# A change to a kernel

A Trainium2 kernel in raw Bass. Each change is traced through the code before it is run; then its result is given, and at the end why.

## The inputs

From the reference program:

~~~python
D_MODEL = 1024
BATCH = 1
SEQ = 1024
DEPTH = 1
PLE_DIM = 256
MLA_HEADS = 4
QK_NOPE_DIM = 128
QK_ROPE_DIM = 64
QK_HEAD_DIM = QK_NOPE_DIM + QK_ROPE_DIM
V_HEAD_DIM = 128
Q_LORA_RANK = 256
KV_LORA_RANK = 128
ROPE_THETA = 10000.0
MLA_WIDTH = MLA_HEADS * V_HEAD_DIM
Q_BLOCK = 128
MLSTM_HEADS = 4
MLSTM_HEAD_DIM = 128
MLSTM_WIDTH = MLSTM_HEADS * MLSTM_HEAD_DIM
CONV_WIDTH = 4
CHUNK = 64
D_MIX = MLA_WIDTH + MLSTM_WIDTH
IN_SIZES = (Q_LORA_RANK, KV_LORA_RANK, QK_ROPE_DIM, MLSTM_WIDTH, MLSTM_WIDTH, MLSTM_WIDTH, MLSTM_WIDTH, MLSTM_HEADS, MLSTM_HEADS)
D_IN = sum(IN_SIZES)
D_FF = ((8 * D_MODEL + 3 * 256 - 1) // (3 * 256)) * 256
EPS = 1e-6
N_MIXERS = 2
POOL_EXPAND = 2
D_POOL = POOL_EXPAND * D_MODEL
POOL_WINDOWS = (2, 4, 8, 16)
N_POOL_GROUPS = len(POOL_WINDOWS)
POOL_GROUP = D_POOL // N_POOL_GROUPS
HEAD_DIM = 64
N_HEADS = D_MODEL // HEAD_DIM
N_KV = 4
HPG = N_HEADS // N_KV
D_ATT = N_HEADS * HEAD_DIM
D_KV = N_KV * HEAD_DIM
N_BRANCH = 3
def setup_inputs(seed=0):
    out = dict(first_inputs(seed))
    for name, value in second_inputs(seed + 1).items():
        if name != "x":
            out[name + "_2"] = value
    return out
def setup_inputs(seed=0):
    import zlib
    import numpy as np
    out = dict(_drawn_inputs(seed))
    spreads = {}
    factors = {'q_norm': 5.979,
     'kv_norm': 3.629,
     'conv_b': 18.407,
     'gate_bias_i': 200.0,
     'ln_g_2': 21.896,
     'ln_b_2': 22.506,
     'pool_scale_2': 73.297,
     'mlstm_norm': 7.061}
    for name, (base, spread) in spreads.items():
        noise = np.random.default_rng([zlib.crc32(name.encode()), seed]).standard_normal(out[name].shape)
        drawn = base * np.exp(spread * noise) if base else spread * noise
        out[name] = __import__('jax').numpy.asarray(drawn.astype(out[name].dtype))
    for name, factor in factors.items():
        out[name] = (out[name] * factor).astype(out[name].dtype)
    return out
~~~

## The kernel

This version passes the check below. Parts that the changes do not touch are left out, as marked.

~~~python
from contextlib import ExitStack
import concourse.bass as bass
from concourse import mybir
F32 = mybir.dt.float32
F32R = mybir.dt.float32r
I32 = mybir.dt.int32
ACT = mybir.ActivationFunctionType
ALU = mybir.AluOpType
AX = mybir.AxisListType
P = 128
S = 1024
D = 1024
HALF = 512
TB = S // P
# ... lines 15 to 27 left out
MH_SCALE = 128.0 ** -0.5
# ... lines 29 to 57 left out
def build(nc, a, out):
    ctx = ExitStack()
    with ctx:
# ... lines 61 to 188 left out
        vo = at("vo", [P, TB, P + 1], O1)
# ... lines 190 to 192 left out
        e_buf, d_t, inter, s_t, q_in, k_w = (
            at(name, [P, 2, P], O2 + 544 + KB * j)
            for j, name in enumerate(("e_buf", "d_t", "inter", "s_t", "q_in", "k_w")))
# ... lines 196 to 274 left out
        ps = ctx.enter_context(nc.psum_tensor("ps", [P, 8, HALF], F32))
# ... lines 276 to 312 left out
        st_full, mk_full, e_ready, dt_ready, ib_ready, st_ready, mk_nat, kw_ready, qin_ready = map(sem, (
            "st_full", "mk_full", "e_ready", "dt_ready", "ib_ready", "st_ready", "mk_nat", "kw_ready", "qin_ready"))
        num_full, num_taken, cn_full, cn_done = map(sem, (
            "num_full", "num_taken", "cn_full", "cn_done"))
# ... lines 317 to 515 left out
        def sp_program(sp):
# ... lines 517 to 640 left out
            for h in range(HEADS - 1):
                sp.wait_ge(up_full, FULL_HEAD[h])
                head_weights(h + 1)
                sp.wait_ge(dt_ready, 8 * h + 8)
# ... lines 645 to 871 left out
        def pool_program(pool):
# ... lines 873 to 921 left out
            def chunk_exponents(h, i):
                if i == 0:
                    pool.wait_ge(head_g, 48 * h + 48)
                if i >= 2:
                    pool.wait_ge(dt_ready, 8 * h + i - 1)
                g.tensor_tensor(e_buf[:, i % 2, :], r_b[:, i * P:(i + 1) * P], causal_t[:], ALU.add).then_inc(e_ready, 1)
            def carried_queries(h, i):
                pool.wait_ge(ib_ready, 8 * h + i + 1)
                if i >= 2:
                    pool.wait_ge(num_full, 8 * h + i - 1)
                g.tensor_tensor(q_in[:, i % 2, :], m_queries(h)[:, i * P:(i + 1) * P], inter[:, i % 2, :],
                                ALU.mult).then_inc(qin_ready, 1)
# ... lines 934 to 1130 left out
        def pe_program(pe):
            mm, tr = nc.tensor.matmul, nc.tensor.transpose
# ... lines 1133 to 1135 left out
            def three(out_ap, terms, start=True, stop=True, onto=False):
                n = 3 * len(terms)
                j = 0
                for lh, ll, rh, rl in terms:
                    for l, r in ((lh, rh), (lh, rl), (ll, rh)):
                        last = mm(out_ap, l, r, start=(start and j == 0), stop=(stop and j == n - 1), skip_group_check=onto)
# ... lines 1142 to 1164 left out
            for _ in range(15):
                mm(ps[:, 0, 0:P], ones[:], ones[:], start=True, stop=True)
# ... lines 1167 to 1169 left out
            for _ in range(6):
                mm(ps[:, 0, 0:P], ones[:], ones[:], start=True, stop=True)
            QUARTER = S // 4
            def spread_columns(q):
# ... lines 1174 to 1177 left out
                mm(ps[:, SPREAD_BANK, 0:QUARTER], ones[:], spread[:, cs], start=True, stop=True).then_inc(gain_spread, 1)
            def first_terms(ks):
                for k in ks:
                    if k % 2 == 0:
                        pe.wait_ge(rows_split, k // 2 + 1)
                    for m in range(2):
                        w_h = wcols(0, k, m)[0]
                        mm(quarter_out(0, m), w_h, u_hi[:, k, 0:QUARTER], start=(k == 0), stop=False)
                        mm(quarter_out(0, m), w_h, u_lo[:, k, 0:QUARTER], start=False, stop=False)
            def first_low_terms(ks):
                for k in ks:
                    for m in range(2):
                        mm(quarter_out(0, m), wcols(0, k, m)[1], u_hi[:, k, 0:QUARTER], start=False, stop=(k == KD - 1))
            def in_quarter(q, spread_at=None):
                ts = slice(q * QUARTER, (q + 1) * QUARTER)
                for k in range(KD):
                    if k % 2 == 0:
                        pe.wait_ge(rows_split, 4 * q + k // 2 + 1)
                    for m in range(2):
                        w_h, w_l = wcols(0, k, m)
                        mm(quarter_out(q, m), w_h, u_hi[:, k, ts], start=(k == 0), stop=False)
                        mm(quarter_out(q, m), w_h, u_lo[:, k, ts], start=False, stop=False)
                        last = mm(quarter_out(q, m), w_l, u_hi[:, k, ts], start=False, stop=(k == KD - 1))
# ... lines 1201 to 1231 left out
            for j in range(4):
                cs = slice((j % 2) * HALF, (j % 2 + 1) * HALF)
                mm(ps[:, j, :], ones_r[:], sq_hi[:, j // 2, cs], start=True, stop=False)
                mm(ps[:, j, :], ones_r[:], sq_lo[:, j // 2, cs], start=False, stop=True).then_inc(in_full, 1)
# ... lines 1236 to 1277 left out
                        pe.wait_ge(up_taken, TAKEN_V[n])
                    latent_rows(ps[:, n, :], wqn_hi, wqn_lo, slice(0, NOPE), n).then_inc(up_full, 1)
            def up_rotary(pair, n, parts=(0, 1)):
                if 0 in parts:
                    pe.wait_ge(heads_split, SPLIT_HEAD[pair] if pair else 1)
                if pair == 0:
                    pe.wait_ge(c11_ready, IN_QUADS - 1)
                    pe.wait_ge(quad_summed, 4 * (IN_QUADS - 1))
                elif 0 in parts:
                    pe.wait_ge(probs_done, 8 * n + 7)
                else:
                    pe.wait_ge(st_ready, 8 * n + 8)
                for e in parts:
                    latent_rows(ps[:, turned_bank(pair, n, e), :], wqr_hi, wqr_lo, slice(P * e, P * e + P), n).then_inc(up_full, 1)
            def up_keys(h):
                for n in range(2):
                    if h == 0:
                        pe.wait_ge(up_taken, TAKEN_V[2 + n])
                    elif n == 0:
                        pe.wait_ge(num_taken, 8 * h)
                        pe.wait_ge(cn_done, 7 * h)
                    elif KEY_BANK[h][n] == 4:
                        pe.wait_ge(o_taken, 8 * h)
                    ts = slice(n * HALF, (n + 1) * HALF)
                    three(ps[:, KEY_BANK[h][n], :], [(wk_hi[:], wk_lo[:], c_kv_hi[:, ts], c_kv_lo[:, ts])]).then_inc(up_full, 1)
            def chunk_rows(h):
                if h == HEADS - 1:
                    pe.wait_ge(heads_split, LAST_ROWS)
                else:
                    pe.wait_ge(mqkv_ready, 1)
                pe.wait_ge(up_split, 4 * h + 2)
                for t in range(TB - 1):
                    last = tr(ps[:, t // 4, (t % 4) * P:(t % 4 + 1) * P], m_keys(h)[:, t * P:(t + 1) * P], ident[:])
                    if t in (3, TB - 2):
                        last.then_inc(mk_full, 1)
            def head_rows(h, banks):
                pe.wait_ge(hs_ready, h + 1)
                for t in range(TB):
                    last = tr(ps[:, banks[t // 4], (t % 4) * P:(t % 4 + 1) * P], h_nat[:, t, 0:P], ident[:])
                    if t % 4 == 3:
                        last.then_inc(ht_full, 1)
            def scores(h, s):
                i = Q_ORDER[s]
                blk, o = slice(i * P, (i + 1) * P), score_bank(i)
                if s >= 2 and h == HEADS - 1:
                    pe.wait_ge(p_ready, probs_scaled(h, s - 2))
                elif s >= 2:
                    pe.wait_ge(probs_done, 8 * h + s - 1)
                edge = HALF - o % HALF
                for c0, c1 in ((0, min(edge, (i + 1) * P)), (edge, (i + 1) * P)):
                    if c0 >= c1:
                        continue
                    cs = slice(c0, c1)
                    passes = ((q_n_hi[:, blk], k_n_hi[:, cs]), (q_n_hi[:, blk], k_n_lo[:, cs]), (q_n_lo[:, blk], k_n_hi[:, cs]),
                              (q_stack[:, blk], k_pe_hi[:, cs]), (q_stack[:, blk], k_pe_lo[h % 2][:, cs]))
                    for j, (q, k) in enumerate(passes):
                        last = mm(psf[:, o + c0:o + c1], q, k, start=(j == 0), stop=(j == 4))
                    if i == TB - 1 and c0 == 0 and h < HEADS - 1:
                        last.then_inc(s_half, 1)
                last.then_inc(s_full, 1)
            def probs_transposed(h, s):
                n = Q_ORDER[s] + 1
                pe.wait_ge(p_ready, probs_scaled(h, s) - s % 2)
                if s == 0:
                    pe.wait_ge(dve_head, h + 1)
                else:
                    pe.wait_ge(pt_taken, 8 * h + s)
                for j in range(n):
                    if s % 2 and j == n // 2:
                        pe.wait_ge(p_ready, probs_scaled(h, s))
                    last = tr(psf[:, 1024 + j * P:1024 + (j + 1) * P],
                              probs[:, s % 2, j * P:(j + 1) * P], ident[:])
                last.then_inc(pt_full, 1)
            def values(h, s):
                i = Q_ORDER[s]
                pe.wait_ge(pt_taken, 8 * h + s + 1)
                if s >= 1:
                    pe.wait_ge(o_taken, 8 * h + s)
                for j in range(i + 1):
                    last = mm(ps[:, 4, 0:P], v_rows(h, j), probs_t[:, j, :], start=(j == 0), stop=(j == i))
# ... lines 1358 to 1377 stand in the diff
                pe.wait_ge(up_split, 4 * h + 4)
                pe.wait_ge(qp_ready, TURN_LOW[h] - (h == HEADS - 1))
                if h in (1, 2):
                    pe.wait_ge(qp_ready, TURN_READ[1, h - 1])
                chunk_scores(h, 0)
                scores(h, 0)
                pe.wait_ge(mk_nat, 2 * h + 2)
                if h == HEADS - 1:
                    pe.wait_ge(up_taken, TAKEN_HEAD[h])
                    pe.wait_ge(qp_ready, TURN_LOW[h])
                for s in range(TB):
                    if s + 1 < TB:
                        scores(h, s + 1)
                    if 1 <= s < TB - 1:
                        values(h, s - 1)
                    if s == 0:
# ... lines 1394 to 1404 stand in the diff
            up_rotary(0, 1)
            all_values()
            up_queries(0)
            up_keys(0)
            chunk_rows(0)
            pe.wait_ge(kpe_split, US_ROWS + 2)
            for h in range(HEADS - 1):
                head_steps(h)
                if h < 2:
                    up_rotary(1, h, (1,))
                    probs_transposed(h, TB - 1)
                    up_queries(h + 1)
                    values(h, TB - 1)
                    up_keys(h + 1)
                else:
                    up_queries(h + 1)
                    probs_transposed(h, TB - 1)
                    up_keys(h + 1)
                    values(h, TB - 1)
                chunk_rows(h + 1)
                pe.wait_ge(pt_taken, 8 * h + 8)
                head_rows(h, (2, 3))
            head_steps(HEADS - 1)
            probs_transposed(HEADS - 1, TB - 1)
            def f_transposed(t):
                pe.wait_ge(rows_ready, 8 + t + 1)
                if t >= 2:
                    pe.wait_ge(rows_split, 16 + 2 * t - 2)
                for k in range(KD):
                    b = 4 + 2 * (t % 2) + k // 4
                    last = tr(ps[:, b, (k % 4) * P:(k % 4 + 1) * P], f_blk[:, k * P:(k + 1) * P], ident[:])
                    if k % 4 == 3:
                        last.then_inc(rows_full, 1)
            def mixed(t, e):
                pe.wait_ge(msplit_ready, msplit_at(t, e))
                for k in range(4 * e, 4 * e + 4):
                    s = slot_of[k // 2]
                    for n in range(2):
                        o, c = ps[:, 2 * (t % 2) + n, :], (k % 2) * 1024 + n * HALF
                        l_hi, l_lo = mix_hi[t % 2][:, k, :], mix_lo[t % 2][:, k, :]
                        mm(o, l_hi, w_hi[s][:, c:c + HALF], start=(k == 0), stop=False)
                        mm(o, l_hi, w_lo[s][:, c:c + HALF], start=False, stop=False)
                        last = mm(o, l_lo, w_hi[s][:, c:c + HALF], start=False, stop=(k == 7))
                        if k == 7:
                            last.then_inc(mix_full, 1)
                    if t == TB - 1 and k in (1, 3):
                        last.then_inc(mix_used, 1)
            tile_ready(T_OUT + 1)
            mixed(0, 0)
            values(HEADS - 1, TB - 1)
            head_rows(HEADS - 1, (5, 6))
            mixed(1, 0)
            tile_ready(T_OUT + 3)
            mixed(0, 1)
            mixed(1, 1)
            for t in range(2, TB):
                pe.wait_ge(mix_taken, t - 1)
                mixed(t, 0)
                if t == 2:
                    f_transposed(0)
                mixed(t, 1)
                f_transposed(t - 1)
            def gate_block(b, k0=0, k1=KD):
                c, n = b % 2, b // 2
                terms = []
                for k in range(k0, k1):
                    w_h, w_l = ring[2 * c + k // 4]
                    f_h, f_l = f_part[k // 4][n]
                    cs = slice((k % 4) * P, (k % 4 + 1) * P)
                    terms.append((w_h[:, cs], w_l[:, cs], f_h[:, k % 4, :], f_l[:, k % 4, :]))
                last = three(ps[:, b, :], terms, start=(k0 == 0), stop=(k1 == KD))
                if k1 == KD:
                    last.then_inc(std_full, 1)
            factors = (f_part[0][0], f_sum[1], f_sum[0], f_sum[2], f_part[1][0], f_part[1][1], f_sum[3])
            def quad(q, bank0, factors, order=ORDER, sums=None, at=0):
                for i, o in enumerate(order):
                    pe.wait_ge(w_split, IN_BLOCKS + blocks_split(q) + at + i + 1)
                    if sums:
                        sums(o)
                    if o >= 4:
# ... lines 1485 to 1648 left out
            for g in range(GROUPS):
# ... lines 1650 to 1652 left out
                for k in range(4):
                    pe.wait_ge(parted[k // 2], T_POOL + g + 1)
                    pe.wait_ge(pm_split, 4 * g + k + 1)
                    for m in range(4):
# ... lines 1657 to 1660 left out
                        mm(ps[:, m, :], w_hi[1][:, c:c + P], x_h, start=(k == 0), stop=False)
                        mm(ps[:, m, :], w_hi[1][:, c:c + P], x_l, start=False, stop=False)
                        last = mm(ps[:, m, :], w_lo[1][:, c:c + P], x_h, start=False, stop=(k == 3))
# ... lines 1664 to 1700 left out
        def act_program(act):
# ... lines 1702 to 1880 left out
            def copy_values(h):
                if h:
                    act.wait_ge(num_full, 8 * h)
                else:
                    act.wait_ge(v_in, 16)
                f(vo[:, :, 0:P], m_v[:, :, h * P:(h + 1) * P], ACT.Copy).then_inc(mqkv_ready, 1)
# ... lines 1887 to 1905 left out
            def take_chunk_rows(h):
                for j in range(2):
                    n = 4 - j
                    act.wait_ge(mk_full, 2 * h + j + 1)
                    f(k_nat[:, 4 * j:4 * j + n, :], ps[:, j, 0:n * P].rearrange("p (t n) -> p t n", t=n),
                      ACT.Copy, scale=MH_SCALE).then_inc(mk_nat, 1)
# ... lines 1912 to 1922 left out
            def chunk_weights(h, i):
# ... lines 1924 to 1926 left out
                f(d_t[:, i % 2, :], e_buf[:, i % 2, :], ACT.Exp, bias=u_col[:, i:i + 1]).then_inc(dt_ready, 1)
                f(inter[:, i % 2, :], r_b[:, i * P:(i + 1) * P], ACT.Exp, bias=m_prev[:, i:i + 1]).then_inc(ib_ready, 1)
            def row_squares(h, i):
                act.wait_ge(num_taken, 8 * h + i + 1)
                return f(sink[:], h_nat[:, i, 0:P], ACT.Square, accum_out=var8[:, i:i + 1])
            def head_steps(h):
                for s in range(TB):
                    w, i = s % 2, Q_ORDER[s]
                    if s < TB - 1:
                        act.wait_ge(dt_ready, 8 * h + s + 1)
# ... lines 1937 to 1940 left out
                        f(k_w[:, w, :], k_nat[:, s, :], ACT.Copy, scale=d_t[:, w, P - 1:P]).then_inc(kw_ready, 1)
# ... lines 1942 to 1977 left out
            for h in range(HEADS - 1):
# ... lines 1979 to 1983 left out
                if h == HEADS - 2:
# ... lines 1985 to 1993 left out
                    act.wait_ge(qin_ready, 7 * h + 7)
# ... lines 1995 to 2007 left out
                act.wait_ge(qin_ready, 7 * h + 7)
# ... lines 2009 to 2327 left out
        def dve_program(dve):
# ... lines 2329 to 2529 left out
                    dst = [mix[:, 6 + b % 2, half(b // 2)] for b in range(4)]
                if q:
                    iq_sums(q + 1)
                dve.wait_ge(prod_full, 7 * q + 2)
                dve.wait_ge(prod_copied, 3 * q + 1)
                if q:
                    dve.wait_ge(quad_summed, 4 * q)
                v.tensor_tensor(iq_copy[:, 3, :], iq_copy[:, 0, :], ps[:, b0 + 1, :], ALU.add).then_inc(quad_summed, 1)
                if convs:
                    conv(2 * q - 1)
                if q == IN_QUADS - 1:
                    latent_q_parts()
                dve.wait_ge(prod_copied, 3 * q + 3)
                own.do(dve, v.tensor_tensor(iq_copy[:, 1, :], iq_copy[:, 1, :], iq_copy[:, 2, :], ALU.add))
                dve.wait_ge(quad_summed, 4 * q + 1)
                if q == 0:
                    for t in (6, 7):
                        dve.wait_ge(rows_in[t], 32)
                elif convs:
                    dve.wait_ge(conv_done, 2 * q - 1)
                v.tensor_tensor(dst[3], iq_copy[:, 3, :], iq_copy[:, 1, :], ALU.add).then_inc(quad_summed, 1)
                if convs:
                    conv(2 * q - 2)
                    dve.wait_ge(conv_done, 2 * q)
                if q == IN_QUADS - 1:
                    latent_kv_parts()
                for j, b in enumerate((2, 1)):
                    dve.wait_ge(prod_full, 7 * q + 6 + j)
                    v.tensor_tensor(dst[b], iq_copy[:, 3, :], ps[:, b0 + 2 + j, :], ALU.add).then_inc(quad_summed, 1)
            dve.wait_ge(prod_full, IN_BLOCKS)
            v.memset(vo[:, :, P:P + 1], 1.0).then_inc(dve_head, 1)
            def turned_rows(pair, n):
                return q_turned[n if pair == 0 else 0][:]
            def turn_queries(pair, n):
                if pair:
                    dve.wait_ge(qp_ready, TURN_READ[pair, n] - 1)
                dve.wait_ge(up_full, FULL_TURN[pair, n])
                own.mark(v.scalar_tensor_tensor(q_pe[:, half(n)], ps[:, turned_bank(pair, n, 0), :], QK_SCALE, rot[:, half(n)],
                                                ALU.mult, ALU.mult))
                v.scalar_tensor_tensor(turned_rows(pair, n), ps[:, turned_bank(pair, n, 1), :], QK_SCALE, rot_swapped[:, half(n)],
                                       ALU.mult, ALU.mult).then_inc(qp_ready, 1)
            def sum_turned(pair, n):
                own.wait(dve)
                dve.wait_ge(qp_ready, TURN_READ[pair, n])
                v.tensor_tensor(q_pe[:, half(n)], q_pe[:, half(n)], turned_rows(pair, n), ALU.add).then_inc(qp_ready, 1)
            def turned_low(h, n):
                here, there = (PAIR_B, PAIR_A) if h % 2 else (PAIR_A, PAIR_B)
                dve.wait_ge(up_taken, TAKEN_TURN[h][n])
                v.tensor_tensor(q_stack[there, half(n)], q_pe[here, half(n)], q_stack[here, half(n)].bitcast(F32),
                                ALU.subtract).then_inc(qp_ready, 1)
            def split_query(h, n):
                dve.wait_ge(up_taken, TAKEN_Q[h] + n + 1)
                v.scalar_tensor_tensor(q_n_lo[:, half(n)], ps[:, n, :], QK_SCALE, q_n_hi[:, half(n)].bitcast(F32),
                                       ALU.mult, ALU.subtract).then_inc(up_split, 1)
            def split_keys(h):
                for n in range(2):
                    dve.wait_ge(up_taken, TAKEN_K[h] + n + 1)
                    v.tensor_tensor(k_n_lo[:, half(n)], ps[:, KEY_BANK[h][n], :], k_n_hi[:, half(n)].bitcast(F32),
                                    ALU.subtract).then_inc(up_split, 1)
            def split_mix(t, e):
                k, rows = slice(4 * e, 4 * e + 4), mix[:, :, t * P:(t + 1) * P]
                if t >= 2 and e == 0:
                    dve.wait_ge(mix_full, 2 * t - 2)
                own.do(dve, v.tensor_copy(mix_hi[t % 2][:, k, :], rows[:, k, :]))
                v.tensor_tensor(mix_lo[t % 2][:, k, :], rows[:, k, :], mix_hi[t % 2][:, k, :].bitcast(F32),
                                ALU.subtract).then_inc(msplit_ready, 1)
            def mask_block(i):
                block = psf[:, score_bank(i) + i * P:score_bank(i) + (i + 1) * P]
                own.do(dve, v.tensor_tensor(block, block, causal_r[:].bitcast(F32), ALU.add))
            def row_maxima(h, s):
                i = Q_ORDER[s]
                o = score_bank(i)
                if i == TB - 1 and h < HEADS - 1:
                    dve.wait_ge(s_half, h + 1)
                    own.mark(v.tensor_reduce(half_max[:, 0:1], psf[:, o:o + HALF], AX.X, ALU.max, negate=True))
                    dve.wait_ge(s_full, 8 * h + s + 1)
                    mask_block(i)
                    own.do(dve, v.tensor_reduce(half_max[:, 1:2], psf[:, o + HALF:o + (i + 1) * P], AX.X, ALU.max, negate=True))
                    v.tensor_tensor(neg_max[:, i:i + 1], half_max[:, 0:1], half_max[:, 1:2], ALU.min).then_inc(nm_ready, 1)
                    return
# ... lines 2610 to 2615 stand in the diff
                    wide = (i + 1) * P
                    if s == 0:
# ... lines 2618 to 2628 stand in the diff
                    if late:
                        src, o = psf, score_bank(i)
                        if s >= 2:
                            dve.wait_ge(pt_full, 8 * h + s - 1)
                    first = (i + 1) // 2 * P if s % 2 else 0
                    if first:
                        v.tensor_scalar(probs[:, w, 0:first], src[:, o:o + first], row_inv[:, i:i + 1], None,
                                        ALU.mult).then_inc(p_ready, 1)
                    v.tensor_scalar(probs[:, w, first:wide], src[:, o + first:o + wide], row_inv[:, i:i + 1], None,
# ... lines 2638 to 2643 stand in the diff
                        dve.wait_ge(num_full, 8 * h + TB)
                    v.tensor_copy(h_nat[:, s, :], ps[:, 7, 0:P + 1]).then_inc(num_taken, 1)
                    if s == 0:
                        v.tensor_copy(state[:], ps[:, 7, 2 * P:3 * P + 1]).then_inc(cn_done, 1)
                    elif s < TB - 1:
                        dve.wait_ge(cn_done, 7 * h + s)
                        v.scalar_tensor_tensor(state[:], state[:], inter[:, w, P - 1:P], ps[:, 7, 2 * P:3 * P + 1],
                                               ALU.mult, ALU.add).then_inc(cn_done, 1)
                    if late and s in (1, 3):
                        if s == 1:
                            dve.wait_ge(o_taken, 8 * h + 1)
                            dve.wait_ge(mqkv_ready, HEADS + 1)
                            own.mark(v.tensor_copy(mix_hi[0][:, 0:4, :], mix[:, 0:4, 0:P]))
                        else:
                            own.wait(dve)
                            v.tensor_tensor(mix_lo[0][:, 0:4, :], mix[:, 0:4, 0:P], mix_hi[0][:, 0:4, :].bitcast(F32),
                                            ALU.subtract).then_inc(msplit_ready, 1)
            def head_sums(h, late=False):
                dve.wait_ge(num_taken, 8 * h + 8)
                dve.wait_ge(heads_in, 32)
                own.do(dve, v.scalar_tensor_tensor(den, h_nat[:, :, P], -1.0, h_nat[:, :, P], ALU.mult, ALU.max))
                own.do(dve, v.tensor_tensor(den, den, floor_col[:, TB * h:TB * h + TB], ALU.max))
                own.do(dve, v.reciprocal(den_inv, den))
                dve.wait_ge(hsq_ready, h + 1)
                own.do(dve, v.tensor_tensor(var8, var8, den_inv, ALU.mult))
                v.tensor_tensor(var8, var8, den_inv, ALU.mult).then_inc(hvar_ready, 1)
                if late:
                    dve.wait_ge(o_taken, 8 * h + Q_ORDER.index(1) + 1)
                    split_mix(1, 0)
            def norm_head(h):
                dve.wait_ge(act_head, h + 2)
                own.do(dve, v.reciprocal(rs8, sd8))
                own.do(dve, v.tensor_tensor(h_scale, rs8, den_inv, ALU.mult))
                scale = h_scale.rearrange("p (t n) -> p t n", n=1).to_broadcast([P, TB, P])
                v.tensor_tensor(h_nat[:, :, 0:P], h_nat[:, :, 0:P], scale, ALU.mult).then_inc(hs_ready, 1)
            def gate_head(h, banks=(2, 3)):
                dve.wait_ge(in_taken, 25)
                for n in range(2):
                    dve.wait_ge(ht_full, 2 * h + n + 1)
                    rows = mix[:, HEADS + h, half(n)]
                    ins = v.scalar_tensor_tensor(rows, ps[:, banks[n], :], head_gain[:, h:h + 1], rows, ALU.mult, ALU.mult)
                    if n == 0:
                        own.mark(ins)
                    else:
                        ins.then_inc(dve_head, 1)
            dve.wait_ge(early_act, 9)
            turn_queries(0, 0)
            turn_queries(0, 1)
            sum_turned(0, 0)
            sum_turned(0, 1)
            turned_low(0, 0)
            turned_low(0, 1)
            split_query(0, 0)
            split_query(0, 1)
            split_keys(0)
            for h in range(HEADS - 1):
                head_steps(h)
                head_sums(h)
                turned_low(h + 1, 0)
                if h == 0:
                    turned_low(h + 1, 1)
                if h < HEADS - 2:
                    turn_queries(1, h)
                    if h == 1:
                        sum_turned(1, 1)
                    norm_head(h)
                    split_query(h + 1, 0)
                    split_query(h + 1, 1)
                    if h == 1:
                        turned_low(2, 1)
                    else:
                        sum_turned(1, 0)
                    split_keys(h + 1)
                else:
                    split_query(h + 1, 0)
                    norm_head(h)
                    split_query(h + 1, 1)
                    split_keys(h + 1)
                    turned_low(h + 1, 1)
            head_steps(HEADS - 1, late=True)
# ... lines 2724 to 3263 left out
~~~

## The check

Each version is built for the chip and then run in the instruction-level simulator with its race detector on. The run must end, and the outputs must be finite and agree with the reference within bounds. A version can fail by a data race, a semaphore race, a deadlock, NaN or inf, wrong values, a read of memory that it has not written, or a refusal by the build. The simulator fills memory that was never written with NaN and refuses most reads of bytes that still belong to an earlier tile.

## Change 1, to the kernel above

~~~diff
--- before.py
+++ after.py
@@ -1358,20 +1358,21 @@
                 last.then_inc(o_full, 1)
             def chunk_scores(h, i):
                 blk = slice(i * P, (i + 1) * P)
+                if i:
+                    pe.wait_ge(st_ready, 8 * h + i)
                 mm(ps[:, 5, 0:P], m_keys(h)[:, blk], m_queries(h)[:, blk], start=True, stop=True).then_inc(st_full, 1)
             def chunk_state(h, i):
                 pe.wait_ge(st_ready, 8 * h + i + 1)
-                if i < TB - 1:
-                    pe.wait_ge(kw_ready, 7 * h + i + 1)
                 if i >= 1:
-                    pe.wait_ge(qin_ready, 7 * h + i)
                     pe.wait_ge(num_taken, 8 * h + i)
                     pe.wait_ge(cn_done, 7 * h + i)
                 last = mm(ps[:, 7, 0:P + 1], s_t[:, i % 2, :], vo[:, i, :], start=True, stop=(i == 0))
                 if i >= 1:
+                    pe.wait_ge(qin_ready, 7 * h + i)
                     last = mm(ps[:, 7, 0:P + 1], q_in[:, i % 2, :], state[:], start=False, stop=True)
                 last.then_inc(num_full, 1)
                 if i < TB - 1:
+                    pe.wait_ge(kw_ready, 7 * h + i + 1)
                     mm(ps[:, 7, 2 * P:3 * P + 1], k_w[:, i % 2, :], vo[:, i, :], start=True, stop=True).then_inc(cn_full, 1)
             def head_steps(h):
                 pe.wait_ge(up_taken, TAKEN_HEAD[h] - (h == HEADS - 1))
@@ -1394,11 +1395,12 @@
                         pe.wait_ge(mqkv_ready, 2 + h)
                     if s == TB - 1 and h < 2:
                         up_rotary(1, h, (0,))
+                    if s + 1 < TB:
+                        chunk_scores(h, s + 1)
                     chunk_state(h, s)
                     if s == TB - 1:
                         values(h, s - 1)
                     if s + 1 < TB:
-                        chunk_scores(h, s + 1)
                         probs_transposed(h, s)
             pe.wait_ge(latent_split, 1)
             up_rotary(0, 0)
@@ -2610,6 +2612,13 @@
                 dve.wait_ge(s_full, 8 * h + s + 1)
                 mask_block(i)
                 v.tensor_reduce(neg_max[:, i:i + 1], psf[:, o:o + (i + 1) * P], AX.X, ALU.max, negate=True).then_inc(nm_ready, 1)
+            def chunk_weighted(h, s):
+                dve.wait_ge(st_full, 8 * h + s + 1)
+                dve.wait_ge(dt_ready, 8 * h + s + 1)
+                if s >= 2:
+                    dve.wait_ge(num_full, 8 * h + s - 1)
+                v.scalar_tensor_tensor(s_t[:, s % 2, :], ps[:, 5, 0:P], MH_SCALE, d_t[:, s % 2, :],
+                                       ALU.mult, ALU.mult).then_inc(st_ready, 1)
             def head_steps(h, late=False):
                 for s in range(TB):
                     w, i = s % 2, Q_ORDER[s]
@@ -2618,11 +2627,7 @@
                         if h:
                             gate_head(h - 1)
                         row_maxima(h, 0)
-                    dve.wait_ge(st_full, 8 * h + s + 1)
-                    dve.wait_ge(dt_ready, 8 * h + s + 1)
-                    if s >= 2:
-                        dve.wait_ge(num_full, 8 * h + s - 1)
-                    v.scalar_tensor_tensor(s_t[:, w, :], ps[:, 5, 0:P], MH_SCALE, d_t[:, w, :], ALU.mult, ALU.mult).then_inc(st_ready, 1)
+                        chunk_weighted(h, 0)
                     dve.wait_ge(probs_done, 8 * h + s + 1)
                     own.do(dve, v.reciprocal(row_inv[:, i:i + 1], row_sum[:, i:i + 1]))
                     src, o = probs[:, w, :], 0
@@ -2638,6 +2643,7 @@
                                     ALU.mult).then_inc(p_ready, 1)
                     if s + 1 < TB:
                         row_maxima(h, s + 1)
+                        chunk_weighted(h, s + 1)
                     if s < TB - 1:
                         dve.wait_ge(cn_full, 7 * h + s + 1)
                     else:
~~~

### Trace

1. Hunks in order.
 - PE `chunk_scores` gains `pe.wait_ge(st_ready, 8 * h + i)` for i ≥ 1. It touches bank 5, columns 0:128, and `st_full`.
 - PE `chunk_state` moves `qin_ready` between the two bank 7 matmuls, and moves `kw_ready` to just before the state matmul.
 - PE `head_steps` issues `chunk_scores(h, s + 1)` before `chunk_state(h, s)`. It used to follow it.
 - DVE gets `chunk_weighted`: bank 5 and `d_t` in, `s_t` out, `st_ready` up. It is called for chunk 0 inside `if s == 0`, and for chunk s+1 after `row_maxima(h, s + 1)`. The old inline block is gone.

2. Is every chunk weighted exactly once? At s=0 `chunk_weighted(h, 0)` runs, then chunk 1 in the same trip. At s=3 chunk 4 runs, and at s=6 chunk 7. At s=7 `s + 1 < TB` is false. That makes eight increments per head, so `8 * h + i` keeps its meaning. On PE, chunk 0 precedes the loop and chunks 1..7 are issued at s=0..6, also eight `st_full` increments per head.

3. Can PE overwrite bank 5 before DVE reads it? The score matmul for chunk i waits for `st_ready` ≥ 8h+i, that is, chunk i-1 weighted. For h=0: chunk 1 waits for 1, chunk 4 for 4, chunk 7 for 7. The increment sits on the DVE instruction that reads bank 5, so it means the read is complete. For i=0 there is no wait. PE passed `chunk_state(h-1, 7)` before that, with its wait for `st_ready` ≥ 8(h-1)+8, so chunk 7 of the preceding head was read. The new wait replaces the protection that the old issue order gave.

4. `s_t` has two slots. Chunk s+1 overwrites the slot that `chunk_state(h, s-1)` read. For s+1=4 the wait is `num_full` ≥ 8h+3, and the third `num_full` belongs to chunk 2, the slot's previous user. For s+1=7 it is 8h+6, chunk 5. Chunks 0 and 1 have no such wait, but at s=7 of the preceding head DVE executed `dve.wait_ge(num_full, 8 * h + TB)`, which covers both slots. PE reads a slot only after `st_ready` ≥ 8h+i+1.

5. `d_t`: DVE waits for `dt_ready` ≥ 8h+s+1 with its own argument, so chunk 4 waits for 8h+5. The subscript `s % 2` in the function matches `d_t[:, i % 2, :]` on ACT. The waits before ACT's overwrite are left out. The read still precedes its `st_ready` increment, and happens earlier than it used to, so a guard on that count retains its meaning.

6. Could the moved `qin_ready` wait let PE or DVE read early? The second matmul reads `q_in` and comes right after the wait. No other matmul enters bank 7 between the start=True and the accumulating one. The Trainium skill's PSUM page says bits are changed only by TensorE instructions, so a pause in the group is harmless. Bank 7 is free before the first matmul, because `num_taken` ≥ 8h+i and `cn_done` ≥ 7h+i are still ahead of it.

7. DVE reads `inter[:, w, P - 1:P]` with no direct `ib_ready` wait. Is the chain still there? At s=3, DVE waits for `cn_full` ≥ 7h+4. That matmul is issued after PE waited for `qin_ready` ≥ 7h+3, which Pool raises after `ib_ready` ≥ 8h+4. The chain holds. At s=0 DVE copies `state` without reading `inter`.

8. `kw_ready` is now after `num_full`. The only reader of `k_w` is the matmul directly behind the wait. Chunk 0's `num_full` no longer implies `kw_ready`; the printed `num_full` waits guard `s_t`, `q_in`, `vo` and the bank 7 read, none of which needs `k_w` to be written. `vo` is replaced after `num_full` ≥ 8h, chunk 7, and the last `cn_full` matmul precedes that. TensorE matmuls complete in program order, as the skill's TensorE page states.

9. `h_nat` is copied after `cn_full` for s<7. The numerator matmuls come before that matmul in the same in-order stream, so they are complete. At s=7 the wait is on `num_full` itself. The `state` overwrite also comes after the matmul that read the old state.

10. Is there a cycle? Take s=0. PE issues `scores(h, 1)`, waits for `st_ready` 8h+1 and issues chunk 1's scores. DVE raised 8h+1 after `row_maxima(h, 0)`, and `chunk_weighted(h, 0)` itself waits only for chunk 0's scores and `dt_ready`. DVE then waits for `probs_done` 8h+1, the maxima of s=1 and `st_full` 8h+2, which PE supplies without needing anything later from DVE. PE's `chunk_state(h, 0)` then feeds `cn_full`.
 At s=3, PE runs `scores(4)` after `probs_done` for s=2, `values(2)` after `pt_taken` 8h+3 and `o_taken` 8h+2, and then `chunk_scores(4)` after `st_ready` 8h+4, raised in DVE's step 2. DVE's chunk 4 needs `num_full` 8h+3, from PE's step 2. Nothing PE needs there comes from behind DVE's wait.
 At s=6, `chunk_scores(7)` waits for 8h+7, raised in DVE's step 5. At s=7 PE needs `num_taken` 8h+7 from the end of DVE's step 6, whose waits were met by PE's step 6.

11. DVE in step s now needs `dt_ready` for chunk s+1 before it releases `num_taken` for s. Could ACT hold that exponent behind `num_taken` for s? ACT's step lines are mostly left out. Pool's `chunk_exponents` for s+1 waits only for `dt_ready` 8h+s, and its `carried_queries` for s waits for `num_full` 8h+s-1; both are met. `d_t` and `inter` have two slots, and a slot's reuse for s+1 needs only reads of chunk s-1. The deciding position of `chunk_weights` in ACT's loop is unprinted, so this remains a small risk.

12. DVE's wait for `st_full` 8h+s+2 depends on PE's `values(h, s-1)`, hence on ACT's copy of transposed probabilities s-1. If that copy follows ACT's exponential for s+1, `nm_ready` for s+1 was already raised, because `row_maxima` precedes `chunk_weighted`. That closes the loop on this side.

13. `up_rotary(1, n, (1,))` waits for `st_ready` 8n+8, now raised in DVE's step 6. It is issued after `chunk_state(h, 7)`, which waited for `num_taken` 8h+7, after DVE's step 6. It starts no earlier relative to DVE than before.

14. Might scores share bank 5 with the chunk product? `score_bank` is left out. The new `st_ready` for chunk s, when s ≥ 1, follows DVE's `probs_done` wait for step s-1, so older ACT reads are complete. `row_maxima(s+1)` against `chunk_scores(s+1)` was unordered before the move as well. ACT's reads for step s against this matmul used to be behind `kw_ready`, and what that implied rests on unprinted lines.

15. The new DVE operands are one PSUM tensor and one SBUF tensor, with an fp32 SBUF output. The skill allows one PSUM tensor input, and the form is the removed instruction's own.

16. Weighing: no printed dependency is lost, and counts and slots agree. The riskiest access is the early bank 5 write, closed by `pe.wait_ge(st_ready, 8 * h + i)`. What remains is a deadlock through ACT's unprinted order, or a bank 5 conflict. The forecast is a pass.

Verdict before the run: it passes the check (chance of passing: 86 in 100).

### Result

The version passed the check. It also gave the right result on a Trainium2 chip.

## Why change 1 passed

A near version failed with a data race:

~~~text
PsumBankConflict: PSUM bank conflict (core 0): PE WRITE(ps) and the earlier DVE READ(ps) both use PSUM bank 7, partitions 0-31, and nothing orders them: the earlier instruction is DVE instruction #235 and engine PE is only synchronized with DVE instructions through #234.
Prior Instruction I-15349 : DVE TensorCopy out=[dt.float32@state_175_set:[[129, 128], [1, 129]]] in=[dt.float32@ps_set+3840:[[4096, 128], [1, 129]]]  update:S[cn_done]++1
[cut]
~~~

From that version to this one:

~~~diff
--- before.py
+++ after.py
@@ -1366,8 +1366,8 @@
                 if i >= 1:
                     pe.wait_ge(num_taken, 8 * h + i)
+                    pe.wait_ge(cn_done, 7 * h + i)
                 last = mm(ps[:, 7, 0:P + 1], s_t[:, i % 2, :], vo[:, i, :], start=True, stop=(i == 0))
                 if i >= 1:
                     pe.wait_ge(qin_ready, 7 * h + i)
-                    pe.wait_ge(cn_done, 7 * h + i)
                     last = mm(ps[:, 7, 0:P + 1], q_in[:, i % 2, :], state[:], start=False, stop=True)
                 last.then_inc(num_full, 1)
~~~

The place where this could most easily break is `chunk_state`, where waits are moved around the bank 7 matmuls. DVE's `h_nat` copy raises `num_taken`. A second DVE read of bank 7, `ps[:, 7, 2 * P:3 * P + 1]` into `state`, then raises `cn_done`. In this version `pe.wait_ge(cn_done, 7 * h + i)` stays before the first matmul into `ps[:, 7, 0:P + 1]`, while `qin_ready`, which guards `q_in`, moves behind it, and `kw_ready`, which guards `k_w`, moves to just before the state matmul.

The near version puts `cn_done` after that matmul. Offset 3840 is 7·512 + 256, the `2 * P` column of bank 7, and the instruction is the TensorCopy that updates `cn_done`. It is the s = 0 copy, so the PE write is likely the numerator matmul of i = 1. The `h_nat` copy is likely #234, the last DVE instruction that `num_taken` covers; #235 is unordered.

The columns are disjoint, but the rule, from the message and the skill's PSUM page, goes by bank and 32-partition quadrant. `cn_done` therefore guards the bank as well as the data in `state`. The early bank 5 write is held separately by `pe.wait_ge(st_ready, 8 * h + i)`.

The trace in hindsight. The forecast was right. Step 6 decided it: it kept `num_taken` ≥ 8h+i and `cn_done` ≥ 7h+i ahead of the first bank 7 matmul, the order that the near version breaks. Step 16 ranked the bank 5 write as riskiest; step 3 closes that one soundly.

Steps 11, 12 and 14 rested on left-out ACT lines or on `score_bank`. Step 15's "fp32 SBUF output" rested on the unprinted dtype of `s_t`. The pass settles for the simulator the ACT-order deadlock doubt of step 11 and the bank 5 doubt of step 14. The chip gave the right result too, though that run does not prove every schedule.

To carry over. When a wait is moved past a matmul, check every other engine's access to that matmul's PSUM bank, not only the operand the semaphore is named for. A wait for `state` may also be the only order between a read of other columns and the next write to the bank.
